# A change to a kernel

A Trainium2 kernel in Tile. Each change is traced through the code before it is run; then its result is given, and at the end why.

## The inputs

From the reference program:

~~~python
D_MODEL = 1024
BATCH = 1
SEQ = 512
DEPTH = 2
GRID_W = 64
CTX_LEN = 256
N_MIXERS = 2
NORM_EPS = 1e-6
ATTN_HEADS = 16
ATTN_KV_HEADS = 4
HEAD_DIM = D_MODEL // ATTN_HEADS
ATTN_GROUP = ATTN_HEADS // ATTN_KV_HEADS
Q_WIDTH = ATTN_HEADS * HEAD_DIM
KV_WIDTH = ATTN_KV_HEADS * HEAD_DIM
QKV_WIDTH = Q_WIDTH + 2 * KV_WIDTH
AXIS_DIM = HEAD_DIM // 2
ROPE_THETA = 10000.0
Q_BLOCK = 128
HGRN_WIDTH = D_MODEL
HGRN_EXPAND = 128
HGRN_HEADS = HGRN_WIDTH // HGRN_EXPAND
HGRN_DK = HGRN_EXPAND
HGRN_DV = HGRN_WIDTH // HGRN_HEADS
HGRN_CHUNK = 64
FFN_HIDDEN = ((8 * D_MODEL // 3 + 255) // 256) * 256
N_ATTN_LAYERS = (DEPTH + 1) // 2
N_HGRN_LAYERS = DEPTH // 2
kernel_name = 'hybrid_gqa_hgrn2_adaln_prefix_dit'
_drawn_inputs = setup_inputs
def setup_inputs(seed: int = 0) -> dict:
    key = jax.random.key(seed)
    ks = jax.random.split(key, 19)
    D = D_MODEL
    def nrm(k, shape, scale):
        return jax.random.normal(k, shape, jnp.float32) * scale
    return {
        'x': nrm(ks[0], (BATCH, SEQ, D), 1.0),
        'c': nrm(ks[1], (BATCH, D), 1.0),
        'ctx': nrm(ks[2], (BATCH, CTX_LEN, D), 1.0),
        'c_ctx': nrm(ks[3], (D,), 1.0),
        'ada_w': nrm(ks[4], (DEPTH, D, 6 * D), 0.5 * D ** -0.5),
        'ada_b': nrm(ks[5], (DEPTH, 6 * D), 0.02),
        'norm_mix_w': 1.0 + nrm(ks[6], (DEPTH, D), 0.05),
        'norm_ffn_w': 1.0 + nrm(ks[7], (DEPTH, D), 0.05),
        'attn_w_qkv': nrm(ks[8], (N_ATTN_LAYERS, D, QKV_WIDTH), D ** -0.5),
        'attn_q_norm': 1.0 + nrm(ks[9], (N_ATTN_LAYERS, HEAD_DIM), 0.05),
        'attn_k_norm': 1.0 + nrm(ks[10], (N_ATTN_LAYERS, HEAD_DIM), 0.05),
        'attn_w_o': nrm(ks[11], (N_ATTN_LAYERS, Q_WIDTH, D), Q_WIDTH ** -0.5),
        'hgrn_w_in': nrm(ks[12], (N_HGRN_LAYERS, D, 5 * HGRN_WIDTH), D ** -0.5),
        'hgrn_lb_logits': nrm(ks[13], (DEPTH, HGRN_WIDTH), 0.5),
        'hgrn_out_norm': 1.0 + nrm(ks[14], (N_HGRN_LAYERS, HGRN_WIDTH), 0.05),
        'hgrn_w_o': nrm(ks[15], (N_HGRN_LAYERS, HGRN_WIDTH, D), HGRN_WIDTH ** -0.5),
        'ffn_w_in': nrm(ks[16], (DEPTH, D, 2 * FFN_HIDDEN), D ** -0.5),
        'ffn_w_out': nrm(ks[17], (DEPTH, FFN_HIDDEN, D), FFN_HIDDEN ** -0.5),
        'final_norm_w': 1.0 + nrm(ks[18], (D,), 0.05),
    }
def setup_inputs(seed=0):
    import zlib
    import numpy as np
    out = dict(_drawn_inputs(seed))
    spreads = {}
    factors = {'ctx': 3.822,
     'norm_mix_w': 3.68,
     'attn_q_norm': 8.0,
     'attn_k_norm': 8.0,
     'hgrn_out_norm': 7.002,
     'norm_ffn_w': 3.188}
    for name, (base, spread) in spreads.items():
        noise = np.random.default_rng([zlib.crc32(name.encode()), seed]).standard_normal(out[name].shape)
        drawn = base * np.exp(spread * noise) if base else spread * noise
        out[name] = __import__('jax').numpy.asarray(drawn.astype(out[name].dtype))
    for name, factor in factors.items():
        out[name] = (out[name] * factor).astype(out[name].dtype)
    return out
~~~

## The kernel

This version passes the check below. Parts that the changes do not touch are left out, as marked.

~~~python
from contextlib import ExitStack
import concourse.bass as bass
import concourse.tile as tile
from concourse import mybir
from concourse.masks import make_identity
from concourse._compat import with_exitstack
F32 = mybir.dt.float32
F32R = mybir.dt.float32r
U8 = mybir.dt.uint8
AF = mybir.ActivationFunctionType
ALU = mybir.AluOpType
AX = mybir.AxisListType
PSUM = bass.MemoryType.PSUM
P = 128
D = 1024
KT = D // P
NL = 512
NC = 256
T = NL + NC
NT = T // P
NLT = NL // P
EPS = 1e-6
HEADS = 16
KVH = 4
HD = 64
HID = 2816
GH = 8
# ... lines 28 to 51 left out
):
    nc = tc.nc
    PE, DVE, ACT, POOL = nc.tensor, nc.vector, nc.scalar, nc.gpsimd
# ... lines 55 to 58 left out
    ring = pool("ring")
# ... lines 60 to 64 left out
    def s2(name):
        if "s2" in psums:
            return psums["s2"].tile([P, 1024], F32, tag="s2", bufs=3, name=name)
        return psums["pool"].tile([P, 1024], F32, tag="s2", bufs=psums["bufs"]["s2"], name=name)
    def bank(name):
        return psums["pool"].tile([P, 512], F32, tag="b", bufs=psums["bufs"]["b"], name=name)
    def tbank(name):
        return psums["pool"].tile([P, 512], F32, tag="t", bufs=psums["bufs"]["t"], name=name)
    def split(hi, lo, src, eng=None, hi_eng=None):
        if hi_eng is None:
# ... lines 75 to 81 stand in the diff
            n *= s
        def get(kind, dt, bufs):
            t = ring.tile([P, 1024], dt, tag=kind, bufs=bufs, name=f"{kind}_{name}")
            t = t[:, :n]
            if len(shape) == 3:
                t = t.rearrange("p (a b) -> p a b", a=shape[1])
            return t
        raw, hi, lo = get("raw", F32, 4), get("whi", F32R, 3), get("wlo", F32R, 3)
        dma(raw, src)
        split(hi, lo, raw, eng, hi_eng)
        return hi, lo
    def mm3(ps, ahi, alo, bhi, blo, first, last, onto=False):
        kw = dict(skip_group_check=True) if onto else {}
        PE.matmul(ps, ahi, bhi, start=first, stop=False, **kw)
        PE.matmul(ps, ahi, blo, start=False, stop=False, **kw)
        PE.matmul(ps, alo, bhi, start=False, stop=last, **kw)
    pin = tc.keep_in_program_order
    class Fill:
        def __init__(self):
            self.gens = []
        def add(self, gen):
            self.gens.append(gen)
        def step(self, n=1):
            while n > 0 and self.gens:
                try:
                    next(self.gens[0])
                    n -= 1
                except StopIteration:
                    self.gens.pop(0)
        def run(self, budget):
            self.credit = getattr(self, "credit", 0.0) + budget
            while self.credit > 0 and self.gens:
                try:
                    self.credit -= next(self.gens[0]) or 1.0
                except StopIteration:
                    self.gens.pop(0)
        def drain(self):
            self.credit = 0.0
            while self.gens:
                self.step(1)
    pes = psum_pool(s2=3, b=2)
    ident = cst.tile([P, P], F32, name="ident")
    make_identity(nc, ident)
    ones = cst.tile([P, P], F32, name="ones")
    POOL.memset(ones, 1.0)
    epst = cst.tile([P, 1], F32, name="epst")
    POOL.memset(epst, EPS)
    mhalf = cst.tile([P, 1], F32, name="mhalf")
    POOL.memset(mhalf, -0.5)
    fold = cst.tile([P, 32], F32, name="fold")
    POOL.tensor_tensor(fold, ident[:, 0:32], ident[:, 32:64], op=ALU.add)
    for i in (64, 96):
        POOL.tensor_tensor(fold, fold, ident[:, i : i + 32], op=ALU.add)
# ... lines 135 to 145 left out
    def ada_mm(pa, mv, k):
        for j, m in enumerate(mv):
            PE.matmul(pa[32 * j : 32 * (j + 1)], cpad[:, k], m, start=(k == 0), stop=(k == KT - 1))
    def ada_put(pa, rows, dst, bias, nch, nk):
# ... lines 150 to 152 left out
        pt = bank("pta")
        for i in range(0, n, P):
            PE.transpose(pt[:, i : i + w], rows[0:w, i : i + P], ident[0:w, 0:w])
        cols = pt[:, 0:n].rearrange("p (c k r) -> p c k r", c=nch, r=32)[:, :, :, 0:2]
        DVE.tensor_tensor(dst, cols, bias.unsqueeze(3).to_broadcast([P, nch, nk, 2]), op=ALU.add)
# ... lines 158 to 160 left out
    def ada_chunk(ch, pa, rows, load):
        pa = (bank("pa") if pa is None else pa)[:, 0:256]
        for k in range(KT):
# ... lines 164 to 167 left out
            yield
        ada_put(pa, rows(), modc[0][:, ch : ch + 1], ada_bias(0, ch, 1), 1, KT)
    def ada_acc(layer, ch, nv, fp, wide):
        part = fp.tile([P, 2, 32], F32, tag="adpart", name=f"adpart{layer}{ch}")
        two = []
        def load(hf, k):
            src = ada_w[layer, :, ch * D + hf * 512 : ch * D + (hf + 1) * 512]
            if not wide:
                raw = fp.tile([P, 512], F32, tag="adraw", bufs=3, name=f"adw{layer}{ch}{hf}{k}")
                dma(raw, src[k * P : (k + 1) * P])
                return raw
            if k % 2 == 0:
                two.append(ring_raw(f"adw{layer}{ch}{hf}{k}"))
                dma(two[-1].rearrange("p (k n) -> p k n", k=2),
                    src[k * P : (k + 2) * P].rearrange("(k p) n -> p k n", p=P))
            return two[-1][:, (k % 2) * 512 : (k % 2) * 512 + 512]
        for hf in range(2):
            accs = [acc_n[:, 0:512] if wide else
                    fp.tile([P, 512], F32, tag=f"adacc{v}", name=f"adacc{layer}{ch}{hf}{v}") for v in range(nv)]
            ahead = 2 if wide else 3
            raws = [load(hf, i) for i in range(ahead)]
            for k in range(KT):
                raw = raws.pop(0)
                for v, a in enumerate(accs):
# ... lines 192 to 196 left out
                    if v == nv - 1 and k + ahead < KT:
                        raws.append(load(hf, k + ahead))
                    yield
            for v, a in enumerate(accs):
                name = f"adt{layer}{ch}{hf}{v}"
                turned = ring_raw(name)[:, 0:512] if wide else fp.tile([P, 512], F32, tag="sw", bufs=2, name=name)
                pin(DVE.transpose(turned, a))
                DVE.tensor_reduce(part[:, v, 16 * hf : 16 * hf + 16], turned.rearrange("p (j r) -> p j r", r=32),
                                  op=ALU.add, axis=AX.X)
                yield
        for _ in range(5):
            yield
        pc = bank(f"adc{layer}{ch}")
        mv = part[:, 0:nv].rearrange("p v (k j) -> p j k v", j=4)
        for j in range(4):
            PE.matmul(pc[32 * j : 32 * (j + 1), 0 : KT * nv], fold, mv[:, j], start=True, stop=True)
        DVE.tensor_tensor(
            modc[layer][:, ch, :, 0:nv], pc[:, 0 : KT * nv].rearrange("p (k v) -> p k v", v=nv),
            cols1[:, 32 + layer * 48 + ch * 8 :][:, 0:KT].unsqueeze(2).to_broadcast([P, KT, nv]), op=ALU.add,
        )
    def ring_raw(name):
        return ring.tile([P, 1024], F32, tag="raw", bufs=4, name=name)
    def sumsq_add(acc, sqp, h, k, first, eng=None, tag="sq", bufs=2, width=T):
        if first:
            ACT.activation(acc, h, AF.Square)
        else:
            sq = sqp.tile([P, width], F32, tag=tag, bufs=bufs, name=f"sq{k}")
            sq = sq[:, : h.shape[1]]
            ACT.activation(sq, h, AF.Square)
            (eng or DVE).tensor_tensor(acc, acc, sq, op=ALU.add)
    def rstd_cols(pl, acc, n, tag="rc", late=False):
        nt = n // P
        pc = bank("ssq")
        for t in range(nt):
            m = PE.matmul(pc[:, 2 * t : 2 * t + 2], acc[:, t * P : (t + 1) * P], ones[:, 0:2], start=True, stop=True)
# ... lines 232 to 244 stand in the diff
                          op0=ALU.mult, op1=ALU.add)
        POOL.tensor_tensor(rc, rc, mhalf.to_broadcast([P, nt]), op=ALU.pow)
        return rc
    def rstd_psum(dg, rc, n, late=False):
        nt = n // P
        dg = dg[:, 0:n].rearrange("p (t q) -> p t q", q=P)
        DVE.tensor_tensor(dg, ident.unsqueeze(1).to_broadcast([P, nt, P]), rc.unsqueeze(2).to_broadcast([P, nt, P]),
                          op=ALU.mult)
        ps = bank("rstd")[:, 0:n]
        for t in range(nt):
            m = PE.matmul(ps[:, t * P : (t + 1) * P], ones, dg[:, t], start=True, stop=True)
# ... lines 256 to 258 left out
    def modulate(es_pool, hs, rst, which, layer, hn_hi, hn_lo, spans):
# ... lines 260 to 262 left out
        DVE.scalar_tensor_tensor(
            a_c, modc[layer][:, csc], 1.0, nwv.unsqueeze(2).to_broadcast([P, KT, 2]),
            op0=ALU.add, op1=ALU.mult,
        )
        for v, a, e in spans:
            for k in range(KT):
                tmp = es_pool(f"mtmp{v}{k}")[:, : e - a]
                h, l, sh = hn_hi[k][:, a:e], hn_lo[k][:, a:e], mcol(layer, csh, k, v)
                DVE.scalar_tensor_tensor(tmp, hs[k][:, a:e], a_c[:, k, v : v + 1], rst[v], op0=ALU.mult, op1=ALU.mult)
                ACT.activation(h, tmp, AF.Identity, bias=sh)
                if k % 2 == 0:
                    DVE.scalar_tensor_tensor(l, tmp, sh, h.bitcast(F32), op0=ALU.add, op1=ALU.subtract)
                else:
                    ACT.activation(tmp, tmp, AF.Identity, bias=sh)
                    POOL.tensor_tensor(l, tmp, h.bitcast(F32), op=ALU.subtract)
            yield
    SP2 = [(0, 0, NL), (1, NL, T)]
    HALVES = [[[(0, 0, 384)], [(0, 384, NL), (1, NL, T)]], [[(0, 0, 256)], [(0, 256, NL)]]]
    SPH = [(0, 0, NL // 2), (0, NL // 2, NL)]
    def hn_tiles(pl):
        hi = [pl.tile([P, T], F32R, name=f"hnh{k}") for k in range(KT)]
        lo = [pl.tile([P, T], F32R, name=f"hnl{k}") for k in range(KT)]
        return hi, lo
# ... lines 286 to 297 left out
    def row_tile(n, parts, name):
        rt = stp.tile([n, P], F32, name=name)
        at = 0
        for src in parts:
            dma(rt[at : at + src.shape[0]], src)
            at += src.shape[0]
# ... lines 304 to 308 left out
    for t in range(NT):
        xx = xx_tile(f"xx{t}")
        dma(xx, x[0, t * P : (t + 1) * P, :] if t < NLT else ctx_in[0, (t - NLT) * P : (t - NLT + 1) * P, :])
        xt.append(xx)
    rows1 = row_tile(P, [r.rearrange("l (k p) -> (l k) p", p=P) for r in (norm_mix_w, norm_ffn_w, ada_b)], "rows1")
    warm = bank("warm")
    for _ in range(WARM):
        PE.matmul(warm[:, 0:P], ident, ones, start=True, stop=True)
    pr = bank("prc")
    PE.transpose(pr[:, 0:16], rowsc, ident[0:16, 0:16])
# ... lines 319 to 322 left out
    for t in range(NT):
        r = rs0[:, t : t + 1]
        ACT.activation(junk, xt[t], AF.Square, accum_out=r)
        POOL.tensor_scalar(r, r, 1.0 / D, EPS, op0=ALU.mult, op1=ALU.add)
        POOL.tensor_tensor(r, r, mhalf, op=ALU.pow)
        DVE.tensor_scalar(xt[t], xt[t], r, None, op0=ALU.mult)
    pr = bank("pr1")
    PE.transpose(pr[:, 0:P], rows1, ident)
# ... lines 331 to 334 left out
    for n in ADA_GROUPS:
        groups.append((len(groups), sum(g_[2] for g_ in groups), n))
    def ada_group(gi, k0, n):
        wid = 2 * n * P
        per = 1024 // wid
        pa = bank(f"pa{gi}")[:, 0 : max(P, wid // 4)]
        for kk in range(0, KT, per):
# ... lines 342 to 351 left out
            yield
# ... lines 353 to 360 left out
    for g_ in groups:
# ... lines 362 to 366 left out
        ps = s2(f"ptx{k}")
# ... lines 368 to 379 left out
    def kv_load(k0, n):
        src = attn_w_qkv[0, k0 * P : (k0 + n) * P, 1024:1536].rearrange("(a p) n -> p a n", p=P)
        return load_split(src, [P, n, 512], f"wkv{k0}")
    def kv_group(w, k0, n, fill):
        whi, wlo = w
# ... lines 385 to 423 left out
    for nm, wsrc, sc in (("k", attn_k_norm, 1.0), ("q", attn_q_norm, HD ** -0.5)):
# ... lines 425 to 429 left out
        sw = qst.tile([P, NLT, HD], F32, name=f"sw{nm}")
        POOL.tensor_tensor(cw, ropec, w.unsqueeze(1).to_broadcast([P, NLT, HD]), op=ALU.mult)
# ... lines 432 to 441 left out
    def qk_norm_rope(src, tp, nm, eng=POOL):
        w, cw, sw = tabs[nm]
        def tmp(tag, bufs=1):
            tt = qst.tile([P, 512], F32, tag=tag, bufs=bufs, name=tag)
            return tt.rearrange("p (t h d) -> p t h d", t=2, d=HD)
        sq = tmp("qrot", 2)
        ACT.activation(sq, src, AF.Square)
        sst = qst.tile([P, 3, 8], F32, tag="ss", bufs=2, name="ss")
        ss, sr, sa = sst[:, 0], sst[:, 1], sst[:, 2]
# ... lines 451 to 454 left out
        DVE.tensor_tensor(sa, sr, sr, op=ALU.mult)
        DVE.tensor_tensor(sa, sa, ss, op=ALU.mult)
        DVE.tensor_scalar(sa, sa, -0.5, 1.5, op0=ALU.mult, op1=ALU.add)
        DVE.tensor_tensor(ss, sr, sa, op=ALU.mult)
# ... lines 459 to 478 left out
        DVE.tensor_tensor(r, r, sn, op=ALU.add)
# ... lines 480 to 486 left out
    def k_first(tp):
# ... lines 488 to 493 left out
        def second():
            kds = [kd[:, :, g].rearrange("p t a d -> p t (a d)") for g in range(KVH)]
            kds += [kl[:, :, 2 * i : 2 * i + 2].rearrange("p t a d -> p t (a d)") for i in range(KVH // 2)]
            cs = slice(tp * 256, tp * 256 + 256)
            for i in range(0, len(kds), 2):
                pt = bank("ptk")
# ... lines 500 to 513 left out
    def q_first(g, tp, ps):
        eng = DVE if g == KVH - 1 and tp == 2 else POOL
# ... lines 516 to 519 left out
        def second():
            for tt in range(2):
                pt = bank("ptq")
# ... lines 523 to 536 left out
    def first(fn, *args):
# ... lines 538 to 541 left out
    for g in range(KVH):
        ws = []
        for i in range(2):
            src = attn_w_qkv[0, 512 * i : 512 * (i + 1), g * 256 : (g + 1) * 256].rearrange("(k p) n -> p k n", p=P)
# ... lines 546 to 566 left out
        ps = s2("sc")
# ... lines 568 to 582 left out
    hT = [hpool.tile([P, T], F32, name=f"hT{k}") for k in range(KT)]
# ... lines 584 to 602 left out
        ps = early.pop((h, t), None)
# ... lines 604 to 613 left out
    def probs_t(h, t, pf, pth, ptl):
        keys = key_tiles(t)
        qs = slice((t % 2) * P, (t % 2) * P + P)
        for i0 in range(0, len(keys), 3):
            n = min(3, len(keys) - i0)
            pt = tbank("pt")
# ... lines 620 to 623 left out
    def pv_prod(h, qg, pth, ptl, ofp):
# ... lines 625 to 628 left out
        po = bank("po")
# ... lines 630 to 635 left out
    def wo_gen(g, oh, ol):
        wo = [load_split(attn_w_o[0, k * P : (k + 1) * P, :], [P, D], f"wo{k}", POOL) for k in (2 * g, 2 * g + 1)]
        for _ in range(2):
            yield
        for o in range(KT):
            osl = slice(o * P, (o + 1) * P)
# ... lines 642 to 648 left out
    fill, pfill = Fill(), Fill()
# ... lines 650 to 665 left out
            ofps[h // 2] = ap_.tile([P, T], F32, tag="sq", bufs=2, name="ofp")
# ... lines 667 to 694 left out
    fill.drain()
    att.close()
    vvs.close()
    acc_n = pool("accn").tile([P, T], F32, name="acc_n")
# ... lines 699 to 701 left out
    def open_x(layer):
        xps["es"] = ctx.enter_context(ExitStack())
        xps["pool"] = pool(f"psumx{layer}", xps["es"], space=PSUM)
    def xbank(name):
        return xps["pool"].tile([P, 512], F32, tag="x", bufs=6, name=name)
    open_x(0)
    def wo_last():
        (ws, prs), = lasts
        for half in HALVES[0]:
            a0, e0 = half[0][1], half[-1][2]
            banks = {}
            def wos(o, i):
                if o not in banks:
                    banks[o] = xbank("wos")
                osl = slice(o * P, (o + 1) * P)
# ... lines 717 to 730 left out
    class Output:
        def __init__(self, fp):
            self.fp, self.turns, self.ob = fp, [], None
        def row(self, o, a, e):
# ... lines 735 to 738 left out
            def turn():
                pt = xbank("fin")
# ... lines 741 to 747 left out
        def store(self, a, e):
# ... lines 749 to 751 left out
            rc = rstd_cols(self.fp, acc_n[:, a:e], e - a)
# ... lines 753 to 759 left out
    def ffn(layer, only_lat, pre, begin, tail=None):
        n = NL if only_lat else T
        H = n // 2
# ... lines 763 to 766 left out
        fp = pool(f"ffn{layer}", es)
        def operand(m, slot=None):
            p_ = fp if layer or m in ("t1", "t3") else hnp
            if layer and m in ("b11", "b21"):
                if not wide_op:
                    wide_op.append(p_.tile([P, 4, 4, H], F32R, tag="xw", name="xw"))
# ... lines 773 to 782 left out
        fill = Fill()
        def ctile(tag, bufs):
            return fp.tile([P, H], F32, tag=tag, bufs=bufs, name=tag)
# ... lines 786 to 792 left out
        def load_next(which=loads):
            key, w, src = which.pop(0)
            if which is loads:
                raw = ring.tile([P, 1024], F32, tag="raw", bufs=4, name=f"raw_{key}")[:, :w]
# ... lines 797 to 800 left out
        def pair_src(j, i):
            c0 = i * HID + j * P
# ... lines 803 to 807 left out
            return [ring.tile([P, 1024], F32R, tag=t, bufs=3, name=f"{t}_w") for t in ("whi", "wlo")]
# ... lines 809 to 830 left out
        def plain(ps, j, i, k, h, first, last):
            hi, lo = w0[j, i]
# ... lines 833 to 848 left out
        def xsplit(m, i, src, eng=DVE):
# ... lines 850 to 854 left out
        def prod(ps, g, m, first):
            hi, lo = g
# ... lines 857 to 894 left out
        def m7(j, g):
# ... lines 896 to 898 left out
            for h, (c, y) in enumerate(((st["c21"], st["Z"]), (st["c22"], st["Y"]))):
                DVE.tensor_tensor(c, c, st["X"], op=ALU.subtract)
                DVE.tensor_tensor(y, c, y, op=ALU.mult)
                hs = slice(h * H, h * H + H)
                split(gh[j][:, hs], gl[j][:, hs], y)
        def fo_mm(p_, g, ps, a, e, jjs):
            j0, nj = parts[p_]
            hi, lo = g
# ... lines 907 to 914 left out
        held = []
# ... lines 916 to 940 left out
        def fo(p_, o, g):
# ... lines 942 to 948 left out
            if p_ == len(parts) - 1:
                held.append((o, g))
                runs = [(o, g, spans[0])]
# ... lines 952 to 975 left out
        def pair_units(j, units):
            sw = []
# ... lines 978 to 980 left out
            def sums():
                sw.append(fp.tile([P, 512], F32, tag="sw", bufs=2, name=f"sw{j}"))
# ... lines 983 to 1022 left out
        at = 0
# ... lines 1024 to 1033 left out
        tiles = {}
        nsplit = [0]
        def split_next():
            u = units[nsplit[0]]
            ti, off = u["at"] // 2, (u["at"] % 2) * 512
            if u["own"]:
                ti, off = u["own"]
                if ti not in tiles and layer:
                    tiles[ti] = [fp.tile([P, 640], F32R, tag=f"fo{c}", bufs=2, name=f"fo{c}") for c in "hl"]
                elif ti not in tiles:
                    tiles[ti] = [fp.tile([P, 3 * 512], F32R, tag=f"x{ti}{c}", name=f"fo{ti}{c}") for c in "hl"]
# ... lines 1045 to 1047 left out
            split(g[0], g[1], u["src"]())
# ... lines 1049 to 1057 left out
        def split_ahead(i):
            while nsplit[0] < len(units) and units[nsplit[0]]["at"] // 2 <= units[i]["at"] // 2 + 2:
                split_next()
        rc, rst = {}, {}
        def start_attention():
            for _ in range(4):
# ... lines 1064 to 1066 left out
            for h in range(2):
                hs = slice(h * H, (h + 1) * H)
                for o in range(KT):
                    next(pre)
                    sumsq_add(acc_n[:, hs], fp, hT[o][:, hs], o, o == 0, DVE if o % 2 else POOL, tag="sw", bufs=2, width=512)
                    if h == 1 and o == 1:
                        rc[0] = rstd_cols(fp, acc_n[:, 0:H], H, "rc0")
                    if h == 1 and o == 3:
                        rst[0] = rstd_psum(ctile("c22", 2), rc[0], H)
                    if h == 1 and o >= 5:
                        xhalf(o - 5, 0)
            for _ in pre:
                pass
            late_pool.append(pool(f"ffn{layer}g", es, side="right"))
            ps0 = [{}, {}]
            for k in range(KT):
                if k >= 3:
                    xhalf(k, 0)
                if k == 0:
                    rc[1] = rstd_cols(fp, acc_n[:, H:n], H, "rc1")
                if k == 5:
                    rst[1] = rstd_psum(ctile("c22", 2), rc[1], H)
# ... lines 1089 to 1099 left out
            for _ in range(4):
# ... lines 1101 to 1111 left out
            for i in range(4):
                b11, b12, b21, b22 = blocks(i)
                pin(POOL.tensor_tensor(b11, b11, b12, op=ALU.subtract))
                xsplit("t1", i, b11)
            for i in range(4):
                b11, b12, b21, b22 = blocks(i)
                pin(POOL.tensor_tensor(b12, b22, b12, op=ALU.subtract))
            for i in range(4):
                b11, b12, b21, b22 = blocks(i)
                pin(DVE.scalar_tensor_tensor(b22, b11, -1.0, b22, op0=ALU.mult, op1=ALU.subtract))
            plain_hidden(0, 1, *ps0)
            for i in range(4):
                b11, b12, b21, b22 = blocks(i)
                pin(DVE.scalar_tensor_tensor(b21, b22, -1.0, b21, op0=ALU.mult, op1=ALU.subtract))
# ... lines 1126 to 1128 left out
            for i in range(4):
                xsplit("t3", i, x[i][:, H:n])
            hidden_tiles(1)
            for i in range(2):
                for k in range(KT):
                    plain(ps1[i], 1, i, k, 1, k == 0, k == KT - 1)
                if i == 0:
                    plain_hidden(1, 0, *ps1)
            split_ahead(0)
            plain_hidden(1, 1, *ps1)
        def start_recurrence():
            for _ in range(4):
# ... lines 1141 to 1151 stand in the diff
                        plain_split(1, i // 7)
                    if h == 1 and i == 2:
# ... lines 1154 to 1160 stand in the diff
            for k in range(KT):
                if k >= 4:
                    xhalf(k, 0)
                if k == 2:
                    rst[1] = rstd_psum(ctile("c22", 2), rc[1], H)
                if k >= 5:
                    xhalf(order[k - 5], 1)
                for j in range(2):
                    for i in range(2):
                        plain(ps[j][i], j, i, k, 0, k == 0, k == KT - 1)
            for _ in range(2):
# ... lines 1172 to 1175 left out
            for i_, k in enumerate(order):
# ... lines 1177 to 1186 left out
            for i in range(4):
                b11, b12, b21, b22 = blocks(i)
                pin(POOL.tensor_tensor(b11, b11, b12, op=ALU.subtract))
            for i in range(4):
                b11, b12, b21, b22 = blocks(i)
                pin(POOL.tensor_tensor(b12, b22, b12, op=ALU.subtract))
            for i in range(2):
                for k in range(KT):
                    plain(ps[1][i], 1, i, k, 1, k == 0, k == KT - 1)
                if i == 0:
                    plain_hidden(0, 1, *ps[0])
                    for i_ in range(4):
                        xsplit("t1", i_, x[i_][:, 0:H])
            for _ in range(2):
                load_next()
            for i in range(4):
                b11, b12, b21, b22 = blocks(i)
                pin(DVE.scalar_tensor_tensor(b22, b11, -1.0, b22, op0=ALU.mult, op1=ALU.subtract))
            for i in range(2):
# ... lines 1206 to 1208 left out
                if i == 0:
                    plain_hidden(1, 1, *ps[1])
                    for i_ in range(4):
                        xsplit("t3", i_, x[i_][:, H:n], POOL)
                    for i_ in range(4):
                        b11, b12, b21, b22 = blocks(i_)
                        pin(DVE.scalar_tensor_tensor(b21, b22, -1.0, b21, op0=ALU.mult, op1=ALU.subtract))
            for _ in range(2):
                load_next()
            for _ in range(2):
# ... lines 1219 to 1223 left out
        if begin is not None:
            begin(fill, fp)
        out = Output(fp) if layer else None
        for i, u in enumerate(units):
            u["pe"](u["g"])
            if i < 2:
                m, cs = (("t2", slice(H, n)), ("t4", slice(0, H)))[i]
                xops[m] = operand(m)
                for k in range(4):
                    xsplit(m, k, x[4 + k][:, cs])
            split_ahead(min(i + 1, len(units) - 1))
            fill.step(u["steps"])
        fill.drain()
        if layer:
            out.end()
        es.close()
    def ada_ffn(layer, ch, fp, wide=False):
        nv = 2 if layer == 0 or ch < 2 else 1
        yield from ada_acc(layer, ch, nv, fp, wide)
# ... lines 1243 to 1245 left out
    lbt = cst.tile([P, 6, GH], F32, name="lbt")
    lb, oml, noml = lbt[:, 3], lbt[:, 4], lbt[:, 5]
    def lower_bounds():
        DVE.tensor_tensor(lbt[:, 0], lbl[:, 0], lbl[:, 1], op=ALU.max)
        for l in range(2):
            DVE.tensor_tensor(lbt[:, 1 + l], lbl[:, l], lbt[:, 0], op=ALU.subtract)
# ... lines 1252 to 1256 left out
        DVE.tensor_tensor(lb, lbt[:, 1], lbt[:, 2], op=ALU.add)
        DVE.tensor_tensor(lb, lb, lbt[:, 1], op=ALU.subtract)
        DVE.tensor_scalar(oml, lb, -1.0, 1.0, op0=ALU.mult, op1=ALU.add)
        DVE.tensor_scalar(noml, oml, -1.0, None, op0=ALU.mult)
    def ada_mix(fill, fp):
        lower_bounds()
        for ch in (0, 1, 2, 3, 5):
            fill.add(ada_ffn(1, ch, fp))
    rst1 = [None, None]
    hg = ExitStack()
    def norm_tail(fp, o):
        if o == 2:
            rst1.append(rstd_cols(fp, acc_n[:, :NL], NL))
        elif o == 4:
            rst1[0] = rstd_psum(fp.tile([P, T], F32, tag="g8", bufs=1, name="dg"), rst1.pop(), NL)
    hnp = pool("hnp", hg)
    ffn(0, False, wo_last(), ada_mix, tail=norm_tail)
    xps["es"].close()
    s2es = ctx.enter_context(ExitStack())
    psums["s2"] = pool("psums2", s2es, space=PSUM)
    hop = pool("hgrno", side="right")
    hp = pool("hgrn", hg)
    hi, lo = [], []
    for m in ("b11", "b21", "t4", "b22"):
        for c, ts in (("h", hi), ("l", lo)):
            t2 = hnp.tile([P, 2, T], F32R, tag=f"x{m}{c}", name=f"hn{m}{c}")
            ts += [t2[:, 0], t2[:, 1]]
    def ctx_rstd():
        rc = rstd_cols(hp, acc_n[:, NL:T], NC, late=True)
        yield
        rst1[1] = rstd_psum(hp.tile([P, NL], F32, tag="A", bufs=2, name="dg"), rc, NC, late=True)
        yield
    turns = [0]
    mts = [hnp.tile([P, 2, T], F32, tag=f"xt2{c}", name=f"mt{c}") for c in "hl"]
    def mtmp(name):
        i = turns[0] % 4
        turns[0] += 1
        return mts[i % 2][:, i // 2]
    mods = modulate(mtmp, hT, rst1, "mix", 1, hi, lo, SP2)
    next(mods)
    masks = hp.tile([P, 7, P], U8, name="masks")
    mraw = hp.tile([P, 7, P], F32, tag="S", name="mraw")
    dma(mraw, scan_masks)
# ... lines 1300 to 1309 stand in the diff
                mm3(ps[:, 0:256], hi[k][:, ts_], lo[k][:, ts_], wh[:, k % 4], wl[:, k % 4], k == 0, k == KT - 1)
            evac(t, ps[:, 0:256])
            yield 2.6
    def trans_proj(c0, ps, spans, name):
        wh, wl = w_in(c0, P, 0, KT, name)
        for _, a, e in spans:
            for k in range(KT):
                mm3(ps[:, a:e], wh[:, k], wl[:, k], hi[k][:, a:e], lo[k][:, a:e], k == 0, k == KT - 1)
                if k % 4 == 3 and not (k == KT - 1 and e == spans[-1][2]):
                    yield (e - a) / 197.0
    def lvl(ap, b):
        return ap.rearrange("p (a h b) -> p a h b", h=2, b=b)
    hv = {}
    def pair_proj(pr_):
        v2 = hnp.tile([P, NT, 256], F32, tag=f"xt2{'hl'[pr_ % 2]}", name="v2")
        sg2 = hp.tile([P, NLT, 256], F32, tag="sg2", bufs=1, name="sg2")
        hv["v", pr_], hv["g", pr_] = v2, sg2
        yield from token_proj(4 * D + pr_ * 256, NT, f"hv{pr_}", lambda t, ps: ACT.copy(v2[:, t], ps))
    def gate_proj(pr_):
        sg2 = hv["g", pr_]
        yield from token_proj(D + pr_ * 256, NLT, f"hg{pr_}",
                              lambda t, ps: ACT.activation(sg2[:, t], ps, AF.Sigmoid))
    def head_proj(h):
        qps = s2("hq")
        yield from trans_proj(h * P, qps, SP2[:1], f"hq{h}")
        head_q(h, qps)
        yield 2.6
        for d in range(2):
            zps = s2("hz")
            yield from trans_proj((2 + d) * D + h * P, zps, SP2, f"hz{h}{d}")
            head_z(h, d, zps)
            yield 1.3
    def head_q(h, qps):
        q = hp.tile([P, NL], F32, tag="q", bufs=2, name="q")
        ACT.copy(q, qps[:, 0:NL])
        FB = hp.tile([P, 2, T], F32, tag="FB", name="FB")
        KD = hp.tile([P, 2, T], F32, tag="KD", bufs=2, name="KD")
        QD = hp.tile([P, 2, NL], F32, tag="QD", bufs=2, name="QD")
        hv["x", h] = (q, FB, KD, QD)
    def head_z(h, d, zps):
# ... lines 1350 to 1357 stand in the diff
        pss = [s2("h0") for _ in range(3)]
        order = [[(0, 0), (1, 0)], [(1, 1), (2, 0)], [(2, 1)]]
        ctx = ctx_rstd()
        for n_, step in enumerate(order):
            for k in range(KT):
                if n_ == 0 and k in (2, 4):
                    next(ctx)
                if n_ == 0 and k == 4:
                    for _ in mods:
                        pass
                for i, sp in step:
                    _, a, e = SP2[sp]
                    mm3(pss[i][:, a:e], ws[i][0][:, k], ws[i][1][:, k], hi[k][:, a:e], lo[k][:, a:e],
                        k == 0, k == KT - 1)
# ... lines 1372 to 1385 stand in the diff
        ACT.copy(A, ps)
        yield
        tot = FB
        QDf = QD.rearrange("p d t -> p (d t)")
        for li, b in enumerate(LEVELS):
# ... lines 1391 to 1397 stand in the diff
                one = QDf[:, base : base + 1]
                dims = [[2 * b, P // (2 * b)], [b - NL, 2]]
                if b > 1:
                    dims.append([1, b])
                mv = bass.AP(tensor=one.tensor, offset=one.offset, ap=[list(one.ap[0])] + dims)
                PE.matmul(ps[:, cs], kc[:, cs], mv, start=True, stop=True)
            t2 = tot.rearrange("p d (a h) -> p d a h", h=2)
            def scale(eng, dst, half, d, src_half):
                n = dst.shape[1] // (2 * b)
                view = lvl(dst, b)[:, :, half]
                f = t2[:, d, 0:n, src_half].unsqueeze(2).to_broadcast([P, n, b])
                eng.tensor_tensor(view, view, f, op=ALU.mult)
            scale(POOL, KD[:, 0], 0, 0, 1)
            scale(POOL, KD[:, 1], 1, 1, 0)
            scale(DVE, QD[:, 0], 1, 0, 0)
            scale(DVE, QD[:, 1], 0, 1, 1)
            nt = hp.tile([P, 2, T // (2 * b)], F32, tag=f"tot{2 * b}", name=f"tot{2 * b}")
            DVE.tensor_tensor(nt, t2[:, :, :, 0], t2[:, :, :, 1], op=ALU.mult)
            DVE.copy_predicated(
                A.rearrange("p (c t) -> p c t", t=P),
                masks[:, li].unsqueeze(1).to_broadcast([P, NLT, P]),
                ps.rearrange("p (c t) -> p c t", t=P),
            )
            tot = nt
            yield
        order = {0: [4, 5, 0, 1, 2], 1: [5, 4, 3, 2, 1]}
        S = hp.tile([P, 2, NLT, P], F32, tag="S", name="S")
        KtT = hp.tile([P, 10, P], F32, tag="KtT", name="KtT")
# ... lines 1426 to 1432 stand in the diff
        yield
        for d in range(2):
            lat = [0, 1, 2, 3] if d == 0 else [3, 2, 1, 0]
# ... lines 1436 to 1442 stand in the diff
            ACT.copy(prev, pus[0])
            for i, ck in enumerate(order[d][1:], 1):
                dst = S[:, d, lat[i - 1]]
# ... lines 1446 to 1478 stand in the diff
        if pr_ == GH // 2 - 2:
            for k in (GH - 2, GH - 1):
                hv["w", k] = ring_raw(f"raw_hwo{k}")
                dma(hv["w", k], hgrn_w_o[0, k * P : (k + 1) * P, :])
# ... lines 1483 to 1489 stand in the diff
            yield 1.3
    def hgrn_wo_last():
        ks = (GH - 2, GH - 1)
        wo = []
        for k in ks:
# ... lines 1495 to 1512 stand in the diff
                for i in todo:
                    mm3(ps, wo[i][0][:, osl], wo[i][1][:, osl], os_[i][0][:, a:e], os_[i][1][:, a:e],
                        i == 0, i == 1, True)
                residual(o, ps, 1, 2, 0, a, e)
                yield o
    NSTEP = 14
    first_head()
    fill = Fill()
    fill.add(pair_proj(0))
    fill.drain()
    pin(DVE.tensor_copy(masks, mraw))
    afill = Fill()
    afill.add(ada_ffn(1, 4, hp, True))
    tail = None
# ... lines 1527 to 1532 stand in the diff
            if h >= 2:
                budget += 10.4
        else:
# ... lines 1536 to 1542 stand in the diff
            next(cur)
            fill.run(budget / (NSTEP - 2))
            if h and i % 3 == 1:
                afill.step(1)
            if i == 2 and tail is not None:
                for _ in tail:
                    pass
                tail = None
                if h % 2 == 0:
                    fill.add(wo_pair(h // 2 - 1))
# ... lines 1553 to 1559 stand in the diff
        next(sa)
        fill.run(TAIL_BUDGET[0])
        if i == 0:
# ... lines 1563 to 1584 stand in the diff
_OUTS = [((1, 512, 1024), 'float32')]
def _tables():
    import numpy as np
    f = np.float32
    pos = np.arange(NL)
    inv = (f(10000.0) ** (-(np.arange(16, dtype=f) * f(2.0) / f(32)))).astype(f)
    ar = (pos // 64).astype(f)[:, None] * inv
    ac = (pos % 64).astype(f)[:, None] * inv
    cr, sr, cc, sc = np.cos(ar), np.sin(ar), np.cos(ac), np.sin(ac)
    cos = np.concatenate([cr, cr, cc, cc], axis=1).astype(f)
    sin = np.concatenate([-sr, sr, -sc, sc], axis=1).astype(f)
# ... lines 1596 to 1598 left out
    masks = np.stack(ms, axis=1).astype(f)
    return {"rope_cos": cos, "rope_sin": sin, "scan_masks": np.ascontiguousarray(masks)}
def kernel(**inputs):
# ... lines 1602 to 1608 left out
    every = [(n, _np.ascontiguousarray(inputs[n])) for n in _INS] + list(_tables().items())
    for name, a in every:
        arrays[f"in_{name}_dram"] = a
        args.append(nc.dram_tensor(f"in_{name}_dram", a.shape, _mybir.dt.from_np(a.dtype), kind="ExternalInput").ap())
    for i, (shape, dtype) in enumerate(_OUTS):
        dt = _mybir.dt.from_np(_np.dtype(dtype))
        args.append(nc.dram_tensor(f"out_{i}_dram", shape, dt, kind="ExternalOutput").ap())
# ... lines 1616 to 1620 left out
~~~

## The check

Each version is built for the chip and then run in the instruction-level simulator with its race detector on. The run must end, and the outputs must be finite and agree with the reference within bounds. A version can fail by a data race, a semaphore race, a deadlock, NaN or inf, wrong values, a read of memory that it has not written, or a refusal by the build. The simulator fills memory that was never written with NaN and refuses most reads of bytes that still belong to an earlier tile. Tile gives a tile its slot at its first write; tiles of one tag take their slots in the order in which the code first writes them, while other ready work may be reordered; a deadlock over slots is found when the kernel is built. The race detector takes semaphore waits and drains, with what follows from them, as order. Queue order serves between TensorE's matmuls and transposes, except in the row-tile case below; on another engine it does not order a compute instruction's write after an earlier compute instruction's read, whatever the distance. It also counts as data races, when nothing orders them, two engines on one PSUM bank and 32-partition quadrant, reads included; two matmuls from different row tiles of one tiling mode into one bank and quadrant; and two Pool instructions in which different Q7 cores both read or both write the same 16 partitions, the cores being counted from each operand's start partition. A wait on an engine's compute instruction covers its earlier compute instructions. Most reads of SBUF or PSUM bytes last written under another tensor's name are refused, padding included.

## Change 1, to the kernel above

~~~diff
--- before.py
+++ after.py
@@ -75,7 +75,7 @@
             ACT.copy(hi, src)
         else:
             hi_eng.tensor_copy(hi, src)
-        (eng or DVE).tensor_tensor(lo, src, hi.bitcast(F32), op=ALU.subtract)
+        return (eng or DVE).tensor_tensor(lo, src, hi.bitcast(F32), op=ALU.subtract)
     def load_split(src, shape, name, eng=None, hi_eng=None):
         n = 1
         for s in shape[1:]:
@@ -232,13 +232,6 @@
             if late:
                 pin(m)
         return rstd_of(pl, pc, nt, tag)
-    def sumsq_cols(pc, sqp, h, first, last):
-        nt = h.shape[1] // P
-        sq = sqp.tile([P, 512], F32, tag="sw", bufs=2, name="sq")[:, : nt * P]
-        ACT.activation(sq, h, AF.Square)
-        for t in range(nt):
-            PE.matmul(pc[:, 2 * t : 2 * t + 2], sq[:, t * P : (t + 1) * P], ones[:, 0:2],
-                      start=first and t == 0, stop=last, skip_group_check=True)
     def rstd_of(pl, pc, nt, tag="rc"):
         rc = pl.tile([P, NT], F32, tag=tag, name="rc")[:, :nt]
         DVE.tensor_scalar(rc, pc[:, 0 : 2 * nt].rearrange("p (t v) -> p t v", v=2)[:, :, 0], 1.0 / D, EPS,
@@ -1141,11 +1134,10 @@
                 load_next()
             order = [0, 4, 1, 5, 2, 6, 3, 7]
             for h in range(2):
-                pc = None
+                hs = slice(h * H, (h + 1) * H)
                 for i in range(KT):
                     o = next(pre)
-                    pc = pc or bank("ssq")
-                    sumsq_cols(pc, fp, hT[o][:, h * H : (h + 1) * H], i == 0, i == KT - 1)
+                    sumsq_add(acc_n[:, hs], fp, hT[o][:, hs], o, i == 0, DVE if i % 2 else POOL, tag="sw", bufs=2, width=512)
                     if h == 0 and i % 2 == 0 and i < 4:
                         plain_split(0, i // 2)
                     if h == 0 and i in (5, 7):
@@ -1154,7 +1146,7 @@
                         rst[0] = rstd_psum(ctile("c22", 2), rc[0], H)
                     if h == 1 and i >= 4:
                         xhalf(i - 4, 0)
-                rc[h] = rstd_of(fp, pc, H // P, f"rc{h}")
+                rc[h] = rstd_cols(fp, acc_n[:, hs], H, f"rc{h}")
             for _ in pre:
                 pass
             ps = [[{}, {}] for _ in range(nplain)]
@@ -1300,10 +1292,13 @@
     def w_in(c0, n, k0, nk, name, eng=None):
         src = hgrn_w_in[0, k0 * P : (k0 + nk) * P, c0 : c0 + n].rearrange("(k p) n -> p k n", p=P)
         return load_split(src, [P, nk, n], name, eng)
+    single = []
+    def fbank(name):
+        return xbank(name) if single else s2(name)
     def token_proj(c0, ntok, name, evac):
         ws = [w_in(c0, 256, 4 * i, 4, f"{name}{i}") for i in range(2)]
         for t in range(ntok):
-            ps = s2(name)
+            ps = fbank(name)
             ts_ = slice(t * P, (t + 1) * P)
             for k in range(KT):
                 wh, wl = ws[k // 4]
@@ -1350,8 +1345,8 @@
         q, FB, KD, QD = hv["x", h]
         sg = hp.tile([P, T], F32, tag="sq", bufs=2, name="sgz")
         ACT.activation(sg, zps[:, :T], AF.Sigmoid)
-        POOL.tensor_scalar(FB[:, d], sg, oml[:, h : h + 1], lb[:, h : h + 1], op0=ALU.mult, op1=ALU.add)
-        POOL.tensor_scalar(KD[:, d], sg, noml[:, h : h + 1], oml[:, h : h + 1], op0=ALU.mult, op1=ALU.add)
+        ACT.activation(FB[:, d], sg, AF.Identity, scale=oml[:, h : h + 1], bias=lb[:, h : h + 1])
+        ACT.activation(KD[:, d], sg, AF.Identity, scale=noml[:, h : h + 1], bias=oml[:, h : h + 1])
         DVE.tensor_tensor(QD[:, d], q, FB[:, d, 0:NL], op=ALU.mult)
     def first_head():
         ws = [w_in(c0, P, 0, KT, f"h0{c0}", POOL if c0 else None) for c0 in (0, 2 * D, 3 * D)]
@@ -1372,14 +1367,14 @@
         head_q(0, pss[0])
         for d in range(2):
             head_z(0, d, pss[1 + d])
-    def scan_head(h):
+    def scan_head(h, sbank=bank):
         q, FB, KD, QD = hv.pop(("x", h))
         v2, sg2 = hv["v", h // 2], hv["g", h // 2]
         dsl = slice((h % 2) * P, (h % 2) * P + P)
         kfb = hp.tile([P, NL], F32, tag="kfb", name="kfb")
         DVE.tensor_tensor(kfb, KD[:, 0, 0:NL], KD[:, 1, 0:NL], op=ALU.add)
         A = hp.tile([P, NL], F32, tag="A", bufs=2, name="A")
-        ps = bank("lv")
+        ps = sbank("lv")
         for ck in range(NLT):
             cs = slice(ck * P, (ck + 1) * P)
             PE.matmul(ps[:, cs], kfb[:, cs], q[:, cs], start=True, stop=True)
@@ -1391,7 +1386,7 @@
             kc = hp.tile([P, NL], F32, tag="kc", bufs=2, name="kc")
             for half in range(2):
                 ACT.copy(lvl(kc, b)[:, :, half], lvl(KD[:, half, 0:NL], b)[:, :, half])
-            ps = bank("lv")
+            ps = sbank("lv")
             for ck in range(NLT):
                 cs = slice(ck * P, (ck + 1) * P)
                 base = NL + ck * P
@@ -1426,7 +1421,7 @@
         seq = [(d, ck) for d in range(2) for ck in order[d]]
         for i0 in range(0, 10, 4):
             part = seq[i0 : i0 + 4]
-            pt = bank("ktp")
+            pt = sbank("ktp")
             for i, (d, ck) in enumerate(part):
                 PE.transpose(pt[:, i * P : (i + 1) * P], KD[:, d, ck * P : (ck + 1) * P], ident)
             ACT.copy(KtT[:, i0 : i0 + len(part)], pt[:, : len(part) * P].rearrange("p (c t) -> p c t", t=P))
@@ -1436,7 +1431,7 @@
             pus = []
             for i, ck in enumerate(order[d]):
                 if i % 4 == 0:
-                    pu = bank("pu")
+                    pu = sbank("pu")
                 pus.append(pu[:, (i % 4) * P : (i % 4 + 1) * P])
                 PE.matmul(pus[i], KtT[:, d * 5 + i], v2[:, ck, dsl], start=True, stop=True)
             prev = hp.tile([P, P], F32, tag="s0", bufs=2, name="s0")
@@ -1446,33 +1441,43 @@
                 DVE.scalar_tensor_tensor(dst, prev, tot[:, d, ck : ck + 1], pus[i], op0=ALU.mult, op1=ALU.add)
                 prev = dst
             yield
-        po = bank("ho")
+        po = sbank("ho")
         for ck in range(NLT):
             cs = slice(ck * P, (ck + 1) * P)
             PE.matmul(po[:, cs], A[:, cs], v2[:, ck, dsl], start=True, stop=False)
             PE.matmul(po[:, cs], QD[:, 0, cs], S[:, 0, ck], start=False, stop=False)
             PE.matmul(po[:, cs], QD[:, 1, cs], S[:, 1, ck], start=False, stop=True)
         sq = hp.tile([P, NL], F32, tag="kfb", name="osq")
-        ACT.activation(sq, po, AF.Square)
         ss = hp.tile([P, NLT], F32, tag="oss", bufs=2, name="oss")
-        DVE.tensor_reduce(ss, sq.rearrange("p (c d) -> p c d", d=P), op=ALU.add, axis=AX.X)
-        POOL.tensor_scalar(ss, ss, 1.0 / P, EPS, op0=ALU.mult, op1=ALU.add)
-        POOL.tensor_tensor(ss, ss, mhalf.to_broadcast([P, NLT]), op=ALU.pow)
         on = hp.tile([P, NLT, P], F32, tag="on", name="on")
-        DVE.tensor_tensor(on, po.rearrange("p (c d) -> p c d", d=P),
-                          ss.unsqueeze(2).to_broadcast([P, NLT, P]), op=ALU.mult)
-        (DVE if h == GH - 1 else POOL).tensor_tensor(on, on, sg2[:, :, dsl], op=ALU.mult)
+        runs = [(0, 2), (2, NLT)] if h == GH - 1 else [(0, NLT)]
+        for c0, c1 in runs:
+            cs, sh = slice(c0 * P, c1 * P), ss[:, c0:c1]
+            ACT.activation(sq[:, cs], po[:, cs], AF.Square)
+            DVE.tensor_reduce(sh, sq[:, cs].rearrange("p (c d) -> p c d", d=P), op=ALU.add, axis=AX.X)
+            POOL.tensor_scalar(sh, sh, 1.0 / P, EPS, op0=ALU.mult, op1=ALU.add)
+            POOL.tensor_tensor(sh, sh, mhalf.to_broadcast([P, c1 - c0]), op=ALU.pow)
+            if h < GH - 2:
+                DVE.tensor_tensor(on, po.rearrange("p (c d) -> p c d", d=P),
+                                  ss.unsqueeze(2).to_broadcast([P, NLT, P]), op=ALU.mult)
+                POOL.tensor_tensor(on, on, sg2[:, :, dsl], op=ALU.mult)
+                continue
+            for ck in range(c0, c1):
+                DVE.scalar_tensor_tensor(on[:, ck], po[:, ck * P : (ck + 1) * P], ss[:, ck : ck + 1],
+                                         sg2[:, ck, dsl], op0=ALU.mult, op1=ALU.mult)
         yield
         yield
         yield
-        pt = bank("hot")
-        for ck in range(NLT):
-            PE.transpose(pt[:, ck * P : (ck + 1) * P], on[:, ck], ident)
         wcol = cols2[:, 32 + h : 33 + h]
         oth = hop.tile([P, NL], F32R, tag=f"oth{h % 2}", name="oth")
         otl = hop.tile([P, NL], F32R, tag=f"otl{h % 2}", name="otl")
-        ACT.activation(oth, pt, AF.Copy, scale=wcol)
-        DVE.scalar_tensor_tensor(otl, pt, wcol, oth.bitcast(F32), op0=ALU.mult, op1=ALU.subtract)
+        for c0, c1 in runs:
+            cs = slice(c0 * P, c1 * P)
+            pt = bank("hot")[:, cs]
+            for i, ck in enumerate(range(c0, c1)):
+                PE.transpose(pt[:, i * P : (i + 1) * P], on[:, ck], ident)
+            ACT.activation(oth[:, cs], pt, AF.Copy, scale=wcol)
+            DVE.scalar_tensor_tensor(otl[:, cs], pt, wcol, oth[:, cs].bitcast(F32), op0=ALU.mult, op1=ALU.subtract)
         hv["o", h] = (oth, otl)
     def wo_pair(pr_):
         wo = [load_split(hgrn_w_o[0, k * P : (k + 1) * P, :], [P, D], f"hwo{k}") for k in (2 * pr_, 2 * pr_ + 1)]
@@ -1483,7 +1488,7 @@
         os_ = [hv.pop(("o", 2 * pr_ + i)) for i in range(2)]
         for (_, a, e), o in [(s_, o) for s_ in SP2[:1] for o in range(KT)]:
             osl = slice(o * P, (o + 1) * P)
-            ps = s2("hwo")[:, 0 : e - a]
+            ps = fbank("hwo")[:, 0 : e - a]
             for i in range(2):
                 mm3(ps, wo[i][0][:, osl], wo[i][1][:, osl], os_[i][0][:, a:e], os_[i][1][:, a:e], i == 0, i == 1)
             residual(o, ps, 1, 2, 0, a, e)
@@ -1495,18 +1500,24 @@
             t = [ring.tile([P, 1024], F32R, tag=tag, bufs=3, name=f"{tag}_hwo{k}") for tag in ("whi", "wlo")]
             split(t[0], t[1], hv.pop(("w", k)))
             wo.append(t)
+        banks = []
+        def first_rows(h):
+            oh, ol = hv["o", GH - 2]
+            a, e = h * (NL // 2), (h + 1) * (NL // 2)
+            for o in range(6):
+                osl = slice(o * P, (o + 1) * P)
+                if h == 0:
+                    banks.append(xbank("hwo"))
+                mm3(banks[o][:, a:e], wo[0][0][:, osl], wo[0][1][:, osl], oh[:, a:e], ol[:, a:e], True, False, True)
+        first_rows(0)
+        yield None
         os_ = [hv.pop(("o", k)) for k in ks]
-        banks = []
-        for o in range(6):
-            banks.append(xbank("hwo"))
-            osl = slice(o * P, (o + 1) * P)
-            mm3(banks[o], wo[0][0][:, osl], wo[0][1][:, osl], os_[0][0], os_[0][1], True, False, True)
         for h, (_, a, e) in enumerate(SPH):
             both = bank("hwo") if h == 0 else None
             for o in range(KT):
                 osl = slice(o * P, (o + 1) * P)
                 if o < 6:
-                    ps, todo = banks[o][:, a:e], (1,)
+                    ps, todo = banks[o][:, a:e], (1,) if h == 0 else (0, 1)
                 else:
                     both = both or xbank("hwo")
                     ps, todo = both[:, (o - 6) * 256 : (o - 6) * 256 + 256], (0, 1)
@@ -1527,6 +1538,8 @@
     for h in range(GH - 2):
         fill = Fill()
         budget = 20.8
+        if h == 0:
+            fill.add(head_proj(1))
         if h % 2 == 0:
             fill.add(gate_proj(h // 2))
             budget += 10.4
@@ -1536,7 +1549,7 @@
             fill.add(head_proj(h + 1))
             fill.add(pair_proj(h // 2 + 1))
             budget += 15.6
-        if h % 2 == 0:
+        if h % 2 == 0 and h:
             fill.add(head_proj(h + 1))
         cur = scan_head(h)
         for i in range(NSTEP - 2):
@@ -1553,7 +1566,7 @@
         fill.drain()
         tail = cur
     afill.drain()
-    sa, sb = scan_head(GH - 2), scan_head(GH - 1)
+    sa, sb = scan_head(GH - 2), scan_head(GH - 1, xbank)
     fill = Fill()
     fill.add(head_proj(GH - 1))
     for i in range(2):
@@ -1563,22 +1576,23 @@
             for _ in tail:
                 pass
     fill.drain()
+    s2es.close()
+    open_x(1)
+    single.append(True)
     fill.add(gate_proj(GH // 2 - 1))
     fill.add(wo_pair(GH // 2 - 2))
     next(sa)
-    live = [sb, sa]
-    while live:
-        for g_ in list(live):
-            try:
-                next(g_)
-            except StopIteration:
-                live.remove(g_)
+    for i in range(NSTEP - 2):
+        next(sb)
+        next(sa, None)
         fill.run(TAIL_BUDGET[1])
     fill.drain()
+    wlast = hgrn_wo_last()
+    next(wlast)
+    for _ in sb:
+        pass
     hg.close()
-    s2es.close()
-    open_x(1)
-    ffn(1, True, hgrn_wo_last(), None)
+    ffn(1, True, wlast, None)
 _INS = ['x', 'c', 'ctx', 'c_ctx', 'ada_w', 'ada_b', 'norm_mix_w', 'norm_ffn_w', 'attn_w_qkv',
         'attn_q_norm', 'attn_k_norm', 'attn_w_o', 'hgrn_w_in', 'hgrn_lb_logits', 'hgrn_out_norm',
         'hgrn_w_o', 'ffn_w_in', 'ffn_w_out', 'final_norm_w']
~~~

### Trace

1. Hunks in order.
 - `split` returns its last instruction.
 - `sumsq_cols` is deleted.
 - `start_recurrence`: squares go into `acc_n[:, hs]` through `sumsq_add` (tag "sw", 2 bufs); `rc[h]` comes from `rstd_cols`.
 - `fbank` picks `xbank` once `single` is non-empty; `token_proj` and `wo_pair` use it.
 - `head_z`: FB and KD move from POOL to ACT.
 - `scan_head` gets `sbank`; its norm is fused for heads 6 and 7; head 7 runs in two halves.
 - `hgrn_wo_last`: `first_rows(0)`, then `yield None`; `todo` changes.
 - Head loop: for h=0, `head_proj(1)` comes before `gate_proj(0)`.
 - Tail: `s2es.close()` and `open_x(1)` move up, the loop has 12 rounds, and `next(wlast)` precedes the end of `sb` and `hg.close()`.

2. `split` and `sumsq_cols`. The return value affects no printed caller. The only printed caller of `sumsq_cols` is replaced in this diff.

3. `sumsq_add` in `start_recurrence`. H = 256, so hs is 0:256, then 256:512. At i=0 ACT writes `acc_n[:, hs]` whole. At i=1 ACT writes sq, and DVE adds; i=2 goes to POOL; i=7 to DVE. Every operand is SBUF, legal for POOL. Is acc_n still in use? Its last wide user is `ada_ffn(1, 4, hp, True)`, closed by `afill.drain()`; it is one tile under one name, so Tile orders the accesses. `rstd_cols(fp, acc_n[:, hs], H, ...)` gives nt=2 and writes columns 0..3 of bank "ssq", all of which `rstd_of` reads. The "b" tag loosens: ssq is now taken after the eight trips instead of being held beside `both = bank("hwo")`. rc[0] is set before its use at h=1, i=2.

4. `head_z`. Old: sg*oml+lb and sg*noml+oml. New: Identity with a scale and bias column each. The Trainium skill's ScalarE page gives func(scale*in+bias) and allows [128,1] pointer operands. Same values, shapes [P,T].

5. Does the h=0 reorder let `scan_head(0)` read sg2 before gate_proj writes it? `masks` has 7 levels, so the yields are 1 (A), 7 levels, 1 (KtT), 2 (d), 3 = 14, matching NSTEP. The sg2 read lies in next #12, the last of the 12 trips. Budget per trip is (20.8+10.4)/12 = 2.6, and `next(cur)` precedes `fill.run`, so 11 runs, 28.6 in all, come before the read.

6. head_proj(1) costs: q gives 512/197 = 2.598985 and 2.6. Each d gives 2.598985 twice, 1.299492 and 1.3, or 7.797462. The sum is 20.793909. Gate tokens cost 2.6 each. A piece starts while credit is positive. After run 8 the budget is 20.8 against 20.7939, so token 0 starts. At run 11, the budget is 28.6 against 20.7939+7.8 = 28.5939 after three tokens; credit is 0.006, so token 3 runs too. All four tokens are emitted before next #12. The margin is thin, yet it is fixed arithmetic, far above float rounding.

7. FB has one buffer. Could head 1's FB be written before head 0's last FB read in the code? FB of head 0 is read by kfb-era work and at level 0 (`tot = FB`), inside next #2. head_z(1,0) runs only after pieces of about 10.4 have been charged, around run 4. The order is right. KD, QD and q have two buffers each.

8. Tail, sa and sb. The generators are lazy: `sb` starts only after `open_x(1)`, so `xbank` finds the new pool. sa gets 2+1+12 = 15 nexts, which is its 14 yields plus the end; `next(sa, None)` absorbs the StopIteration. Thus `hv["o", 6]` exists before `next(wlast)`. sa's #12 is at i=8, after eight runs of TAIL_BUDGET[1], the same position as in the former live loop. sb's 12 nexts reach `po` and `on`; its last two yields follow.

9. PSUM. s2 is 3 × 2 banks and b is 2: all 8. After `s2es.close()`, x takes 6 banks. `head_proj(7)`, the last s2 user, was drained just before. gate_proj and wo_pair start after `single.append(True)`, hence take x. Closing a PSUM pool while later SBUF pools stay open already occurs with `xps["es"].close()` over hnp.

10. Do the x slots jam? sb holds one or two, the token or wo_pair one. `first_rows` then takes six in turn: it follows `fill.drain()` and sb's po, whose last reader is the `on` loop already emitted. Everything ahead of these six tiles has its releases in code already written. The remaining part of sb uses `bank("hot")`. In the final product the h=1 `xbank("hwo")` at o=6 needs banks[0], finished at o=0 of h=1.

11. One-buffer tags between sa and sb: sb lags three steps. sb's tot128 write at i=7 is coded just before sa's #11 read of the earlier tot128. Does that cycle? sa's #11 needs KtT, v2 and its own pu on the b tag, nothing from sb's blocked multiply, and the scheduler may issue it first. With sb on x there is no b-tag coupling either. S: sa reads at i=8, sb writes at i=9. KtT: sa reads at i=6 and 7, sb writes at i=8.

12. Accumulation in `hgrn_wo_last`. first_rows(0) starts columns 0:256 of banks[o] with start=True; at h=0, i=1 continues with first False and completes them. At h=1 both i run on 256:512, start=True clearing the bits of the whole bank. The Trainium skill's PSUM page says bits, not data, are cleared; the first half is already complete, TensorE writes landing in issue order. Both weights reach both halves. The residual read against a later matmul in that bank is one tile, ordered by bank tracking.

13. Split norm for head 7: runs (0,2),(2,4). ss columns 0:2 and 2:4 and sq halves are each written before use. The fused op reads po from PSUM and sg2 from SBUF: one PSUM input, legal. `pt = bank("hot")[:, cs]` is 256 wide, i is 0..1, and oth/otl halves cover 0:512. ACT's second Square and DVE's first half share po's bank, one tile, hence ordered.

14. `hg.close()` with wlast suspended: it holds ring weights, x banks and hop outputs, none from hg. The ring has 3 whi/wlo slots and wlast uses 2; its raws were loaded in wo_pair(2), drained. The `None` yield is consumed by `next(wlast)`, so ffn sees o = 0..7 twice.

15. Weighing: no fault was found. The riskiest new access is the sg2 read in scan_head(0), closed by `fill.run(budget / (NSTEP - 2))` with credit 0.006 left for token 3. Residual risk is slot scheduling in the tail. The forecast is a pass.

Verdict before the run: it passes the check (chance of passing: 85 in 100).

### Result

The version passed the check.

## Why change 1 passed

A near version deadlocked:

~~~text
DeadlockException: Deadlock detected!
Tile whi_w_14966 (needed by I-14968, InstTensorCopy from kernel.py::75) is waiting for a slot of tag 'whi' of pool 'ring' (bufs=3); all of that tag's slots are held by whi_hwo6_14853, whi_hwo7_14857, whi_w_14923.
Tile hot_14887 (needed by I-14888, InstMatmult from kernel.py::1478) is waiting for a slot of tag 'x' of pool 'psumx1' (bufs=6); all of that tag's slots are held by hwo_14861, hwo_14865, hwo_14869, hwo_14873, hwo_14877, hwo_14881.
[cut]
~~~

From that version to this one:

~~~diff
--- before.py
+++ after.py
@@ -1368,5 +1368,5 @@
         for d in range(2):
             head_z(0, d, pss[1 + d])
-    def scan_head(h, bank=bank):
+    def scan_head(h, sbank=bank):
         q, FB, KD, QD = hv.pop(("x", h))
         v2, sg2 = hv["v", h // 2], hv["g", h // 2]
@@ -1375,5 +1375,5 @@
         DVE.tensor_tensor(kfb, KD[:, 0, 0:NL], KD[:, 1, 0:NL], op=ALU.add)
         A = hp.tile([P, NL], F32, tag="A", bufs=2, name="A")
-        ps = bank("lv")
+        ps = sbank("lv")
         for ck in range(NLT):
             cs = slice(ck * P, (ck + 1) * P)
@@ -1387,5 +1387,5 @@
             for half in range(2):
                 ACT.copy(lvl(kc, b)[:, :, half], lvl(KD[:, half, 0:NL], b)[:, :, half])
-            ps = bank("lv")
+            ps = sbank("lv")
             for ck in range(NLT):
                 cs = slice(ck * P, (ck + 1) * P)
@@ -1422,5 +1422,5 @@
         for i0 in range(0, 10, 4):
             part = seq[i0 : i0 + 4]
-            pt = bank("ktp")
+            pt = sbank("ktp")
             for i, (d, ck) in enumerate(part):
                 PE.transpose(pt[:, i * P : (i + 1) * P], KD[:, d, ck * P : (ck + 1) * P], ident)
@@ -1432,5 +1432,5 @@
             for i, ck in enumerate(order[d]):
                 if i % 4 == 0:
-                    pu = bank("pu")
+                    pu = sbank("pu")
                 pus.append(pu[:, (i % 4) * P : (i % 4 + 1) * P])
                 PE.matmul(pus[i], KtT[:, d * 5 + i], v2[:, ck, dsl], start=True, stop=True)
@@ -1442,5 +1442,5 @@
                 prev = dst
             yield
-        po = bank("ho")
+        po = sbank("ho")
         for ck in range(NLT):
             cs = slice(ck * P, (ck + 1) * P)
~~~

The tightest place is head 7's tail. `next(wlast)` runs `first_rows(0)`, which takes six `xbank("hwo")` banks, the whole x tag (bufs=6). Only then does `for _ in sb: pass` run the transposes. A bank's last product is the one with head 7's `oth`/`otl`, which are built from "hot".

The version holds because the parameter is called `sbank`. "lv", "ktp", "pu" and "ho" go to x, but `pt = bank("hot")[:, cs]` still means the outer helper, tag "b" with two banks, none of them held by `banks`.

In the near version `def scan_head(h, bank=bank)` shadowed that helper. With `xbank` passed in, "hot" asked for x as well. The message shows it: `hot_14887`, needed by the matmul I-14888, waits for an 'x' slot of `psumx1`, and all six are held by `hwo` tiles. Those tiles cannot finish without head 7's output, so the cycle closes.

The 'whi' line is likely a consequence: `whi_hwo6_14853` and `whi_hwo7_14857` are held for the same unfinished products. The rule comes from the message and the code: a tile whose input needs a slot of a tag must not wait on holders that need that tile's result.

On a chip. No chip run of this version is shown, and a pass in the simulator leaves that open.

The trace in hindsight. The forecast was right. Step 10 decided it: six x banks, and "The remaining part of sb uses `bank("hot")`". It did not say that an x "hot" would deadlock there.

Step 3 has a false clause: "all of which `rstd_of` reads". `rstd_of` takes `[:, :, 0]` of each pair, so it reads only columns 0 and 2 of the four; both are written, so the conclusion stands.

Step 7 is false twice. "FB of head 0 is read by kfb-era work": `kfb` adds `KD`, and only level 0's `tot = FB` reads FB there. "pieces of about 10.4 have been charged, around run 4": 5.198985 + 5.197970 + 1.299492 = 11.696447, so `head_z(1, 0)` runs in run 5. Its order stands.

Step 6 recounts exactly: 20.793909, then 28.593909 against 28.6.

Step 5's seven levels come from the mask shape, since `LEVELS` is left out. Step 8's sg2 order rests on the unprinted `TAIL_BUDGET`. The pass settles these, and the slot doubts in step 11, for the checker.

To carry over. When a generator's PSUM helper is made a parameter and its tail runs after another routine has taken every slot of that tag, check each call in the tail for which pool the name now means, and whether the holders need that tail's result.
